# A change to a kernel

A Trainium2 kernel in raw Bass. Each change is traced through the code before it is run; then its result is given, and at the end why.

## The inputs

From the reference program:

~~~python
D_MODEL = 1024
BATCH = 1
SEQ = 1024
DEPTH = 2
D_MIX = D_MODEL
DN_HEADS = 4
DN_DK = 128
DN_DV = 128
DN_CONV = 4
DN_CHUNK = 64
DN_WIDTH = DN_HEADS * DN_DV
DN_KEY_WIDTH = DN_HEADS * DN_DK
GLA_HEADS = 4
GLA_DK = 64
GLA_DV = 128
GLA_GATE_RANK = 16
GLA_TAU = 16.0
GLA_CHUNK = 16
GLA_WIDTH = GLA_HEADS * GLA_DV
GLA_KEY_WIDTH = GLA_HEADS * GLA_DK
IN_SIZES = (DN_KEY_WIDTH, DN_KEY_WIDTH, DN_WIDTH,
            DN_WIDTH,
            DN_HEADS, DN_HEADS,
            GLA_KEY_WIDTH, GLA_KEY_WIDTH, GLA_WIDTH,
            GLA_WIDTH,
            GLA_GATE_RANK)
D_IN_PROJ = 3 * 512 + 512 + 4 + 4 + 256 + 256 + 512 + 512 + 16
DEEPNORM_ALPHA = (2.0 * DEPTH) ** 0.25
DEEPNORM_BETA = (8.0 * DEPTH) ** -0.25
NORM_EPS = 1e-6
GRID_W = 64
N_HEADS = 16
HEAD_DIM = D_MODEL // N_HEADS
NA_ROWS = 8
NA_COLS = 16
NA_QCOLS = NA_COLS
NA_KCOLS = 2 * NA_COLS
GQA_KV_HEADS = 4
GQA_GROUP = N_HEADS // GQA_KV_HEADS
Q_BLOCK = 128
ROPE_THETA = 10000.0
N_GROUPS = 4
TOP_K = 2
def setup_inputs(seed=0):
    out = dict(first_inputs(seed))
    for name, value in second_inputs(seed + 1).items():
        if name != "x":
            out[name + "_2"] = value
    return out
def setup_inputs(seed=0):
    import zlib
    import numpy as np
    out = dict(_drawn_inputs(seed))
    spreads = {}
    factors = {'gla_gate_b': 3.873,
     'dn_norm_g': 7.421,
     'gla_norm_g': 6.919,
     'ada_b_2': 4.082,
     'na_rpb_2': 8.0,
     'gqa_q_norm_2': 33.707,
     'gqa_k_norm_2': 28.215,
     'moe_b_group_2': 8.0,
     'moe_b_expert_2': 6.409}
    for name, (base, spread) in spreads.items():
        noise = np.random.default_rng([zlib.crc32(name.encode()), seed]).standard_normal(out[name].shape)
        drawn = base * np.exp(spread * noise) if base else spread * noise
        out[name] = __import__('jax').numpy.asarray(drawn.astype(out[name].dtype))
    for name, factor in factors.items():
        out[name] = (out[name] * factor).astype(out[name].dtype)
    return out
~~~

## The kernel

This version passes the check below. Parts that the changes do not touch are left out, as marked.

~~~python
import itertools
import numpy as np
import concourse.bass as bass
from concourse import mybir
F32 = mybir.dt.float32
I32 = mybir.dt.int32
ALU = mybir.AluOpType
ACT = mybir.ActivationFunctionType
AX = mybir.AxisListType
P = 128
SEQ = 1024
D = 1024
NT = SEQ // P
NK = D // P
# ... lines 15 to 18 left out
DN_HEADS, GLA_HEADS, DN_DK, GLA_DK, GLA_DV, RANK = 4, 4, 128, 64, 128, 16
# ... lines 20 to 27 left out
LEVELS = [1, 2, 4, 8, 16, 32, 64]
# ... lines 29 to 65 left out
class Steps:
    def __init__(self, engine, semaphore):
        self.engine, self.semaphore, self.count = engine, semaphore, 0
    def settle(self, instruction):
        self.count += 1
        instruction.then_inc(self.semaphore, 1)
        self.engine.wait_ge(self.semaphore, self.count)
def make_memory(nc):
    def sb(name, shape, dt=F32):
        return nc.alloc_sbuf_tensor("sb_" + name, shape, dt)
    m = Places()
    m.sem = {name: nc.alloc_semaphore(name) for name in SEMAPHORES}
# ... lines 78 to 80 left out
    m.pool_dma = [{name: nc.alloc_semaphore(f"{name}_{l}") for name in
# ... lines 82 to 84 left out
    m.ps = nc.alloc_psum_tensor("ps", [P, 8, HALF], F32)
# ... lines 86 to 89 left out
    m.work = sb("work", [P, 20 * SEQ])
    return m
def ident(m, n=P):
    return m.const[0:n, K_IDENT:K_IDENT + n]
def ones(m, rows=P):
    return m.const[0:rows, K_ONES:K_ONES + P]
def banks(m, b, rows=P):
    return m.ps[0:rows, b:b + 2, :].rearrange("p b n -> p (b n)")
def chunks(ap):
    return ap.rearrange("p (c n) -> p c n", n=P)
def spread(ap, n):
    return ap.unsqueeze(2).to_broadcast([ap.shape[0], ap.shape[1], n])
def each_chunk(ap, c=NT):
    return ap.unsqueeze(1).to_broadcast([ap.shape[0], c, ap.shape[1]])
# ... lines 104 to 118 left out
def load_columns(engine, dst, w, column, n, semaphore):
    engine.dma_start(dst, w[:, bass.ds(column, n)].rearrange("(k p) n -> p k n", p=P)).then_inc(semaphore, 16)
def more_memory(nc, m):
    def sb(name, shape, dt=F32):
        return nc.alloc_sbuf_tensor("sb_" + name, shape, dt)
    m.rows = sb("rows", [P, SEQ])
    m.a_log, m.dt_bias = sb("a_log", [36, 1]), sb("dt_bias", [36, 1])
    m.gate_w2 = sb("gate_w2", [64 + RANK, GLA_HEADS * GLA_DK])
    m.g_dram = nc.dram_tensor("scratch_g", [DEPTH, 8, SEQ], F32, kind="Internal").ap()
    m.x_dram = nc.dram_tensor("scratch_x", [SEQ, D], F32, kind="Internal").ap()
    m.one, m.eps6, m.eps5 = sb("one", [P, 1]), sb("eps6", [P, 1]), sb("eps5", [P, 1])
    m.conv, m.G_col, m.beta_col = sb("conv", [P, 52]), sb("G_col", [P, 4, NT]), sb("beta_col", [P, 4, NT])
    m.dn_g, m.gla_g, m.gate_b = m.conv[:, 48:49], m.conv[:, 49:50], m.conv[:, 50:52]
    m.cols, m.cols2 = sb("cols", [P, 64]), sb("cols2", [P, 64])
    m.stats, m.moments = sb("stats", [P, 2, 2, 6]), sb("moments", [P, NT, 2])
# ... lines 134 to 142 stand in the diff
    m.acc_dram = nc.dram_tensor("scratch_acc", [DEPTH, 6, P, D], F32, kind="Internal").ap()
    m.state, m.c_cols = sb("state", [P, 2, P]), sb("c_cols", [P, NK])
    m.v_tok = sb("v_tok", [P, 2, NT * HD])
def constants_stage(nc, m):
# ... lines 147 to 153 left out
DELTA, GATED = "delta", "gated"
# ... lines 155 to 162 left out
MOD_PAIRS = (0, 1, 2, 3, 4, 6)
# ... lines 164 to 167 left out
def piece_places():
    place, used = {}, {6: 0, 7: 0}
    for job, kind in enumerate(JOBS):
        for name, bank in DELTA_PIECES if kind == DELTA else GATED_PIECES:
# ... lines 172 to 175 left out
    for _ in range(n):
# ... lines 177 to 181 left out
def halves(ap):
    return [ap[:, half * HALF:(half + 1) * HALF] for half in range(2)]
SUB = P // 2
def diagonal(ap, block):
    rows = slice(block * SUB, (block + 1) * SUB)
# ... lines 187 to 192 left out
def hybrid_buffers(m):
    b = Places()
    unit = [m.work[:, n * SEQ:(n + 1) * SEQ] for n in range(20)]
# ... lines 196 to 199 left out
    b.X, b.XT, b.BT, b.T1 = unit[15], unit[16], unit[17:19], unit[19]
# ... lines 201 to 223 left out
ACT_SLOTS = {None: MOD_SLOTS, DELTA: {2: "k0", 3: "k1", 4: "decay", 5: "q1", 6: "squares", "u": "v1", "a0": "root", "a3": "z0", "end": "z1"},
             GATED: {2: "gate", 3: "k1", 4: "q0", 5: "q1", 6: "zA1", "u": "zB0", "a0": "zB1", "a2": "vA0", "a4": "vA1",
                     "a6": "vB0", "end": "vB1"}}
FIRST_GATED_SLOTS = {1: "k0", **ACT_SLOTS[GATED]}
DVE_SLOTS = {DELTA: {3: "k", 5: "q", "u": "v", "b1": "norm_k", "a2": "norm_q", "a3": "kk0", "a4": "kk1", "b4": "v_tok0",
                     "a5": "v_tok1", "a6": "k_tok0", "b6": "k_tok1", "a7": "qk0", "end": "qk1"},
             GATED: {0: "gate1", 1: "gate", 3: "B"}, None: {}}
POOL_SLOTS = {DELTA: {2: "difference", 3: "least", 5: "beta", 6: "upper"}, GATED: {}, None: {}}
def hybrid_stage(nc, m, l, a):
    s, b, place = m.sem, hybrid_buffers(m), piece_places()
# ... lines 234 to 240 left out
    convolved, silued, squared, rooted, normed = (s[f"signal_{n}"] for n in range(20, 25))
    least, decayed = s["signal_25"], s["signal_26"]
    xt_first, first_turned, x_first = s["signal_28"], s["signal_29"], s["signal_30"]
    b_ready, t_ready, t_copied, p_ready, x_ready, inverted, x_turned, xt_ready = (s[f"signal_{n}"] for n in range(31, 39))
# ... lines 245 to 263 left out
        bank, n = place[job, name]
# ... lines 265 to 267 left out
        bank, n = place[job, name]
# ... lines 269 to 273 left out
    with nc.Block() as block:
        @block.sync
        def _(sp):
# ... lines 277 to 321 left out
            for job, kind in enumerate(JOBS[1:], 1):
                before = job - 1
                pairs = iter(range(len(MOD_PAIRS) * (job - 2), len(MOD_PAIRS) * (job - 1)) if job >= 2 else ())
# ... lines 325 to 360 left out
        def _(pe):
# ... lines 362 to 509 left out
            def norm_sums(job):
                first = norms_before[job]
# ... lines 512 to 698 left out
        def _(act):
# ... lines 700 to 790 left out
            def norm_roots(job):
                first = norms_before[job]
# ... lines 793 to 800 left out
            def delta_body(j, work):
                slot = FIRST_GATED_SLOTS if kind_after(j) == GATED else ACT_SLOTS[kind_after(j)]
# ... lines 803 to 836 left out
            def gated_body(j, work):
                slot = ACT_SLOTS[kind_after(j)]
# ... lines 839 to 884 left out
            first = prologue(0)
# ... lines 886 to 894 left out
        def _(pool):
# ... lines 896 to 928 left out
            for j, kind in enumerate(JOBS):
                if kind == DELTA:
                    work, slot = prologue(j + 1), POOL_SLOTS[kind_after(j)]
# ... lines 932 to 947 left out
        def _(dve):
# ... lines 949 to 1024 left out
            def mix(job):
                first, g = norms_before[job], job - DN_HEADS
# ... lines 1027 to 1046 left out
            def delta_body(j, work):
                slot = DVE_SLOTS[kind_after(j)]
# ... lines 1049 to 1083 left out
            def gated_body(j, work):
                slot = DVE_SLOTS[kind_after(j)]
                g = j - DN_HEADS
                B, q, k = b.g_B[g], b.g_q[g], b.g_k[g]
                def exponent(n):
                    size = 2 * LEVELS[n]
                    blocks = B.rearrange("p (b n) -> p b n", n=size)
                    middle = blocks[:, :, LEVELS[n] - 1:LEVELS[n]].to_broadcast([P, SEQ // size, size])
# ... lines 1092 to 1097 left out
                def take(i, half):
                    n = 2 * i + half
                    column = K_LEVEL + (i - 1) * P if i else K_IDENT
                    mask = m.const[:, column:column + P].bitcast(I32).unsqueeze(1).to_broadcast([P, 4, P])
                    dve.wait_ge(a_ready, 16 * g + n + 1)
                    for head in range(2):
                        if n >= 2:
                            dve.wait_ge(a_taken, 32 * g + 2 * (n - 2) + head + 1)
                        dve.copy_predicated(chunks(halves(b.attn[head])[half]), mask,
                                            chunks(m.ps[:, 2 * (n % 3) + head, :])).then_inc(a_taken, 1)
# ... lines 1108 to 1165 left out
            first = prologue(0)
# ... lines 1167 to 1180 left out
    for dst, src in rows:
# ... lines 1182 to 1186 left out
def out_stage(nc, m, ln_g, ln_b, eps, gate=None, modulate=None, x_store=None, background=None, begun=0):
    s = m.sem
    unit = [m.work[:, n * SEQ:(n + 1) * SEQ] for n in range(20)]
    g_row, b_row, gate_row, scale_row, shift_row = unit[0:5]
# ... lines 1191 to 1193 left out
    order = (0, 4, 1, 5, 2, 6, 3, 7) if begun else range(NT)
# ... lines 1195 to 1197 left out
    with nc.Block() as block:
# ... lines 1199 to 1208 left out
        def _(pe):
# ... lines 1210 to 1219 left out
            for n, t in enumerate(order):
                if n >= 3:
                    pe.wait_ge(y_taken, n - 2)
                first = 0 if t == 0 else begun if t in part_of else 0
# ... lines 1224 to 1258 left out
        def _(dve):
            dve.memset(unit[14], 0.0).then_inc(s["dve_done"], 1)
            if gate is not None:
                dve.wait_ge(gate_loaded, 16)
                dve.tensor_scalar(gate_row, gate_row, 1.0, None, ALU.add).then_inc(gate_ready, 1)
                dve.wait_ge(gate_ready, 1)
            for n, t in enumerate(order):
# ... lines 1266 to 1270 left out
                if gate is not None:
                    dve.tensor_tensor(y[n % 2], y_t, gate_row, ALU.mult).then_inc(y_gated, 1)
# ... lines 1273 to 1288 left out
                dve.scalar_tensor_tensor(x, x, m.moments[:, t, 0:1], g_row, ALU.subtract, ALU.mult).then_inc(centred, 1)
# ... lines 1290 to 1304 left out
GRID = 64
NA_RHO = 14
def relative_bias(sp, m, a):
    s = m.sem
    rows = m.work[0:120, 14 * SEQ:14 * SEQ + 2 * P].rearrange("p (j n) -> p j n", j=2)
# ... lines 1310 to 1313 left out
    with sp.Fori(0, GRID) as i:
        dst = m.bias_dram[bass.ds((GRID - 1) - i, 1), :, :]
        sp.dma_start(dst.rearrange("a (j p) k -> p (a j) k", p=120),
                     rows[:, :, bass.ds(i, GRID)]).then_inc(s["stored"], 16)
    sp.wait_ge(s["stored"], 16 * GRID)
# ... lines 1319 to 1327 stand in the diff
def neighbourhood_window(t):
    return min(max(2 * t - 4, 0), 8), 9 if 2 <= t <= 5 else 8
def neighbourhood_stage(nc, m, a):
    s = m.sem
    loaded = s["loaded_a"], s["loaded_b"], s["loaded_c"]
# ... lines 1333 to 1335 left out
    pairs, count = D // P, NA_STEPS
    w = [m.work[:, j * SEQ:(j + 1) * SEQ].rearrange("p (k n) -> p k n", k=NK) for j in range(3)]
    q, kT, v = ([m.work[:, (3 + 2 * j + n) * SEQ:(4 + 2 * j + n) * SEQ] for n in range(2)] for j in range(3))
    at = [9 * SEQ]
    def take(n):
        at[0] += n
        return m.work[:, at[0] - n:at[0]]
# ... lines 1343 to 1355 left out
    with nc.Block() as block:
        @block.sync
        def _(sp):
# ... lines 1359 to 1377 left out
            sp.wait_ge(projected, PIECES * pairs)
            load_out_weights(sp, m, a["na_w_o_2"][0], s["stored"])
            sp.wait_ge(s["stored"], 16 * (NK // 2))
        @block.tensor
        def _(pe):
            def project(pair):
                for j in range(PIECES):
# ... lines 1385 to 1387 left out
                    if j % 2 == 0:
                        pe.wait_ge(loaded[j // 2], 16 * (pair + 1))
# ... lines 1390 to 1407 left out
            def scores(i):
                pair, t = divmod(i, NT)
                first, rows = neighbourhood_window(t)
# ... lines 1411 to 1414 left out
                def part(head, b, start, n):
# ... lines 1416 to 1445 left out
            def weigh(i):
                pair, t = divmod(i, NT)
                first, rows = neighbourhood_window(t)
# ... lines 1449 to 1512 left out
        def _(dve):
# ... lines 1514 to 1524 left out
            def add_bias(i):
                pair, t = divmod(i, NT)
                first, rows = neighbourhood_window(t)
# ... lines 1528 to 1572 left out
KV_HEADS, GROUP = 4, 4
# ... lines 1574 to 1587 left out
def group_buffers(m):
    at, b = [0], Places()
    def take(n):
        at[0] += n
        return m.work[:, at[0] - n:at[0]]
# ... lines 1593 to 1600 left out
    b.part = [b.scratch[:, n * 320:(n + 1) * 320].rearrange("p (t h d) -> p t h d", t=half_tiles, h=n_norm)
              for n in range(4)]
# ... lines 1603 to 1606 left out
    for (dst, col, n), semaphore in zip(((slice(0, 4 * HD), g * 4 * HD, 4 * HD),
                                         (slice(4 * HD, 5 * HD), g * HD + D, HD),
                                         (slice(5 * HD, 6 * HD), g * HD + (D + KV_HEADS * HD), HD)), semaphores):
        load_columns(sp, w[:, :, dst], weights, col, n, semaphore)
def grouped_query_stage(nc, m, a):
    s = m.sem
    loaded, tables = s["loaded_a"], s["loaded_b"]
# ... lines 1614 to 1618 left out
    w, raw, scratch, square, part, q, k2, prob, probT = (b.w, b.raw, b.scratch, b.square, b.part, b.q, b.k2, b.prob, b.probT)
# ... lines 1620 to 1628 left out
    with nc.Block() as block:
# ... lines 1630 to 1719 left out
        def _(act):
            def evict(g, n):
# ... lines 1722 to 1733 left out
                else:
                    half, j = divmod(n - NT, 3)
                    dst = q[g % 2][j] if j < 2 else k2[g % 2]
# ... lines 1737 to 1763 left out
            for i in range(count):
                g, n = divmod(i, 16)
                more = g + 1 < KV_HEADS
# ... lines 1767 to 1812 left out
        def _(dve):
# ... lines 1814 to 1849 left out
            for i in range(count):
# ... lines 1851 to 1860 left out
                if g + 1 < KV_HEADS and n in GQA_ROOTS:
                    sum_squares(g + 1, GQA_ROOTS.index(n))
                if i:
                    finish(i - 1)
            finish(count - 1)
    end_stage(nc, m)
def pieces_done(units):
# ... lines 1868 to 1880 stand in the diff
    g_row, b_row, gate_row, scale_row, shift_row = unit[0:5]
    y, h, x_g_row, x_b_row = unit[5:7], unit[7:9], unit[9], unit[10]
    NL = N_GROUPS + N_EXPERTS
    early, late = [11 * SEQ], [0]
    def take(at, *shape):
        n = int(np.prod(shape))
        view = m.work[:, at[0]:at[0] + n]
        at[0] += n
        assert at[0] <= (12 if at is early else 5) * SEQ
        return view.rearrange("p (a b) -> p a b", b=shape[1]) if len(shape) == 2 else view
    w, bias, tokens_i, tokens, e_iota = (take(early, NK, NL), take(early, NL), take(early, NT).bitcast(I32), take(early, NT),
                                         take(early, N_EXPERTS))
    cum = take(early, NT + 1, N_EXPERTS)
    logits, diff, key_g, onehot_g = take(late, NT, NL), *(take(late, NT, N_GROUPS) for _ in range(3))
    top_g, g_id, first, prob, den = (take(late, NT, 1) for _ in range(5))
    prod, chosen, key = take(late, NT * N_EXPERTS), take(late, NT, PER_GROUP), take(late, NT, PER_GROUP)
    top_e, e_loc, e2 = take(late, NT, 2), take(late, NT, 2), take(late, NT, 1)
# ... lines 1898 to 1906 stand in the diff
    (y_ready, y_gated, y_taken, stats_ready, var_ready, ln_ready, root_ready, centred, x_done, scaled, h_done, turned,
     copied, h_stored, gate_ready, x_scaled, x_ready, logits_ready, hot_ready, ranked, exp_in, exp_out, placed, slots_summed,
     slots_ready, tokens_made) = (s[f"signal_{n}"] for n in range(26))
    rows_loaded, gate_loaded, shift_loaded, x_rows_loaded = s["loaded_a"], s["loaded_b"], s["loaded_c"], s["loaded_d"]
    w_loaded, bias_loaded, expert_loaded = s["loaded_e"], s["prefetched"], s["stored"]
    gathered = m.pool_dma[l]["gathered_a"]
    with nc.Block() as block:
        @block.sync
        def _(sp):
# ... lines 1916 to 1929 left out
            for t in range(NT):
# ... lines 1931 to 1934 left out
                sp.dma_start(m.h_dram[t * P:(t + 1) * P, :], h[t % 2]).then_inc(h_stored, 16)
# ... lines 1936 to 1985 left out
        def _(act):
            def copy_out(t):
                for half in range(2):
                    act.wait_ge(turned, 2 * t + half + 1)
                    act.copy(m.mixT[:, 4 * half:4 * half + 4, t * P:(t + 1) * P],
                             chunks(m.ps[:, 6 + half, :])).then_inc(copied, 1)
# ... lines 1992 to 2001 left out
            for n, part in enumerate((diff, e2)):
                act.wait_ge(exp_in, n + 1)
                act.activation(part, part, ACT.Exp).then_inc(exp_out, 1)
        @block.gpsimd
        def _(pool):
            pool.iota(tokens_i, pattern=[[P, NT]], base=0, channel_multiplier=1).then_inc(tokens_made, 1)
# ... lines 2008 to 2020 stand in the diff
            dve.wait_ge(gate_loaded, 16)
            dve.tensor_scalar(gate_row, gate_row, 1.0, None, ALU.add).then_inc(gate_ready, 1)
            dve.wait_ge(gate_ready, 1)
            if x_affine is not None:
                dve.wait_ge(x_rows_loaded, 32)
            for t in range(NT):
# ... lines 2027 to 2033 left out
                dve.tensor_tensor(y[t % 2], banks(m, 2 * (t % 2)), gate_row, ALU.mult).then_inc(y_gated, 1)
# ... lines 2035 to 2046 left out
                dve.scalar_tensor_tensor(x, x, m.moments[:, t, 0:1], g_row, ALU.subtract, ALU.mult).then_inc(centred, 1)
# ... lines 2048 to 2070 left out
            dve.tensor_tensor(diff, group_logits, top_g.to_broadcast([P, NT, N_GROUPS]), ALU.subtract).then_inc(exp_in, 1)
# ... lines 2072 to 2084 left out
            dve.tensor_tensor(e2, top_e[:, :, 1:2], top_e[:, :, 0:1], ALU.subtract).then_inc(exp_in, 1)
# ... lines 2086 to 2094 left out
            dve.tensor_reduce(prob, diff, AX.X, ALU.add)
            do(dve.tensor_scalar(den, e2, 1.0, None, ALU.add))
            do(dve.tensor_tensor(den, den, prob, ALU.mult))
            do(dve.reciprocal(first, den))
# ... lines 2099 to 2126 stand in the diff
            for half in range(2):
                dve.tensor_tensor(places[:, half * NT:(half + 1) * NT, :], each_chunk(iota),
                                  spread(place[:, half * NT:(half + 1) * NT], P), ALU.is_equal).then_inc(placed, 1)
            do(dve.scalar_tensor_tensor(dest, place, float(N_BLOCKS), slot, ALU.mult, ALU.add))
# ... lines 2131 to 2136 stand in the diff
            do(dve.tensor_scalar(ids, ids, float(N_EXPERTS - 1), None, ALU.min))
            dve.tensor_copy(m.overflow[:, 0:OVERFLOW], ids)
            dve.tensor_copy(m.overflow[:, OVERFLOW:OVERFLOW + 1], ends[:, N_EXPERTS - 1:N_EXPERTS])
    end_stage(nc, m)
    m.xT, m.mixT = m.mixT, m.xT
def expert_buffers(m, turned_place, other_place):
# ... lines 2143 to 2157 stand in the diff
    for dst, name, semaphore in zip((buffers.gate_up[n][:, 0, :, :], buffers.gate_up[n][:, 1, :, :], buffers.down[n]),
                                    ("gate", "up", "down"), (semaphores[0], semaphores[0], semaphores[1])):
# ... lines 2160 to 2178 stand in the diff
            pe.wait_ge(*gathered(n))
            if n:
                pe.wait_ge(x_copied, 2 * n)
# ... lines 2182 to 2188 stand in the diff
                pe.wait_ge(x_copied, 2 * (n + 1))
                if n >= 2:
                    pe.wait_ge(multiplied, n - 1)
                if loaded(n, 0):
                    pe.wait_ge(*loaded(n, 0))
            for k in range(NK):
                for j in range(QUARTERS):
# ... lines 2196 to 2208 stand in the diff
            pe.wait_ge(h_copied, n + 1)
            if n:
# ... lines 2211 to 2217 stand in the diff
                                         b.down[n % 2][:, k, j * 2 * P:(j + 1) * 2 * P],
# ... lines 2219 to 2225 stand in the diff
        for n in range(n_blocks):
            if n + 1 < n_blocks:
                product(n + 1, 0)
            turn_h(n)
            if n + 1 < n_blocks:
                product(n + 1, 1)
# ... lines 2232 to 2250 stand in the diff
            copy_x(1)
        for n in range(n_blocks):
# ... lines 2253 to 2259 stand in the diff
                silu(n + 1)
    @block.vector
# ... lines 2262 to 2277 stand in the diff
            copy_x(1)
            dve.wait_ge(s["loaded_c"], 16 * QUARTERS)
            dve.tensor_scalar(b.gate_row, b.gate_row, 1.0, None, ALU.add).then_inc(s["dve_done"], 1)
            dve.wait_ge(s["dve_done"], 1)
        for n in range(n_blocks):
            if n + 2 < n_blocks:
                copy_x(n + 2)
# ... lines 2285 to 2295 stand in the diff
    stored = s["stored"], s["prefetched"]
    with nc.Block() as block:
# ... lines 2298 to 2307 stand in the diff
                    sp.dma_start(b.gate_up[n % 2][:, part, :, :], source(n, name)).then_inc(loads[n % 2][0], 16)
            def load_down(n):
                sp.dma_start(b.down[n % 2], source(n, "down")).then_inc(loads[n % 2][1], 16)
            load_down(1)
            for j in range(QUARTERS):
                sp.dma_start(b.gate_row[j * STRIP:(j + 1) * STRIP, :],
                             gate[j * 2 * P:(j + 1) * 2 * P].partition_broadcast(STRIP)).then_inc(s["loaded_c"], 16)
            load_rows(sp, list(zip(b.ln_rows, ln_rows)), s["loaded_e"])
            sp.wait_ge(up_ready, 1)
            load_gate_up(2)
            for n in range(N_FIXED):
                if n + 3 < N_FIXED:
                    sp.wait_ge(up_ready, n + 2)
                    load_gate_up(n + 3)
                sp.wait_ge(y_ready, n + 1)
# ... lines 2323 to 2329 stand in the diff
                sp.wait_ge(s["loaded_e"], 16 * len(ln_rows))
        @block.gpsimd
        def _(pool):
# ... lines 2333 to 2345 stand in the diff
    with nc.Fori(0, OVERFLOW - later) as o:
        with nc.If(overflow_blocks > o + later):
            with nc.Block() as block:
                @block.sync
                def _(sp):
                    expert = sp.value_load(m.overflow[0:1, bass.ds(o + later, 1)], min_val=0, max_val=N_EXPERTS - 1)
                    load_expert(sp, m, a, l, b, 0, expert, loads[0])
                    sp.wait_ge(y_copied, 1)
                    store_rows(sp, b.y[0], y_blocks[:, bass.ds(o + N_FIXED, 1), :], s["stored"])
                    sp.wait_ge(s["stored"], 16 * QUARTERS)
                @block.gpsimd
                def _(pool):
# ... lines 2358 to 2367 stand in the diff
    s = m.sem
    unit = [m.work[:, n * SEQ:(n + 1) * SEQ] for n in range(20)]
    y = [[unit[2 * n + c] for c in range(2)] for n in range(4)]
    g_row, b_row = expert_buffers(m, m.xT, m.mixT).ln_rows
# ... lines 2372 to 2375 left out
    x_sum, square_sum, scrap = m.cols[:, 16:24], m.cols[:, 24:32], unit[11]
    columns_loaded = s["loaded_a"]
    gathered = [m.pool_dma[l][name] for name in ("combined_a", "combined_b", "combined_c", "combined_d")]
    first_loaded = s["loaded_b"], s["loaded_c"], s["loaded_d"]
    with nc.Block() as block:
        @block.sync
        def _(sp):
            if columns is not None:
                for dst, src in zip((ln_g, ln_b, shift, scale), columns):
                    sp.dma_start(dst, src.rearrange("(k p) -> p k", p=P), allow_slow_non_contiguous=True).then_inc(
# ... lines 2386 to 2388 left out
                for loaded in first_loaded:
                    sp.wait_ge(loaded, 16)
# ... lines 2391 to 2396 left out
        def _(pool):
            for t in range(NT):
                if t >= 4:
                    pool.wait_ge(x_mixed, t - 3)
                for c in range(TOP_K):
                    pool.indirect_dma_start(y[t % 4][c], None, m.y_dram, bass.IndirectOffsetOnAxis(
                        m.dest[:, c, t:t + 1], 0)).then_inc(gathered[t % 4], 16)
        @block.tensor
        def _(pe):
# ... lines 2406 to 2417 left out
            def begin_projection(n):
                for loaded in first_loaded:
                    pe.wait_ge(loaded, 16)
# ... lines 2421 to 2435 left out
        def _(act):
            def weigh(t):
                act.wait_ge(gathered[t % 4], 32 * (t // 4 + 1))
                act.activation(y[t % 4][0], y[t % 4][0], ACT.Copy, scale=m.gates[:, t, 0:1]).then_inc(weighted, 1)
            def copy_out(pair):
                act.wait_ge(turned, 2 * pair + 2)
                act.wait_ge(columns_ready, 1)
                for k in range(NK // 2):
                    dst, src = turned_out(k, pair)
# ... lines 2445 to 2478 left out
        def _(dve):
# ... lines 2480 to 2507 left out
            def copy_out(pair):
                dve.wait_ge(turned, 2 * pair + 2)
                for k in range(NK // 2, NK):
                    dst, src = turned_out(k, pair)
# ... lines 2512 to 2583 left out
~~~

## The check

Each version is built for the chip and then run in the instruction-level simulator with its race detector on. The run must end, and the outputs must be finite and agree with the reference within bounds. A version can fail by a data race, a semaphore race, a deadlock, NaN or inf, wrong values, a read of memory that it has not written, or a refusal by the build. The simulator fills memory that was never written with NaN and refuses most reads of bytes that still belong to an earlier tile.

## Change 1, to the kernel above

~~~diff
--- before.py
+++ after.py
@@ -134,9 +134,10 @@
     m.mods = nc.dram_tensor("scratch_mods", [DEPTH, 6 * D], F32, kind="Internal").ap()
     m.gates, m.dest = sb("gates", [P, NT, TOP_K]), sb("dest", [P, TOP_K, NT], I32)
     m.overflow, m.slots = sb("overflow", [P, OVERFLOW + 1], I32), sb("slots", [P, N_BLOCKS], I32)
+    m.expert_of = sb("expert_of", [P, 1], I32)
     m.index = sb("index", [P, 2], I32)
     m.h_dram = nc.dram_tensor("scratch_h", [SEQ, D], F32, kind="Internal").ap()
-    m.y_dram = nc.dram_tensor("scratch_y", [CAP * N_BLOCKS, D], F32, kind="Internal").ap()
+    m.y_dram = nc.dram_tensor("scratch_y", [P * N_BLOCKS, D], F32, kind="Internal").ap()
     m.bias_dram = nc.dram_tensor("scratch_bias", [64, 240, 64], F32, kind="Internal").ap()
     m.spare = sb("spare", [P, 3 * HALF + 2 * HD + 512])
     m.turned, m.rope_gain = m.spare[:, 0:3 * HALF], m.spare[:, 3 * HALF:]
@@ -1319,9 +1320,9 @@
 def clear_overflow(sp, m):
     s = m.sem
     sp.wait_ge(s["dve_done"], 1)
-    y_blocks = m.y_dram.rearrange("(p b) d -> p b d", p=CAP)
+    y_blocks = m.y_dram.rearrange("(p b) d -> p b d", p=P)
     for b in range(N_EXPERTS, N_BLOCKS):
-        sp.dma_start(y_blocks[:, b, :], m.work[0:CAP, 14 * SEQ:15 * SEQ]).then_inc(s["stored"], 16)
+        sp.dma_start(y_blocks[:, b, :], m.work[:, 14 * SEQ:15 * SEQ]).then_inc(s["stored"], 16)
     sp.wait_ge(s["stored"], 16 * OVERFLOW)
 NA_STEPS = NT * (D // P)
 PIECES = 6
@@ -1868,13 +1869,30 @@
     return units // 4 if units <= 4 * NT else min(NT + units - 4 * NT, GQA_PIECES)
 N_GROUPS, PER_GROUP, N_EXPERTS, D_EXPERT, TOP_K = 4, 8, 32, 512, 2
 STRIP = 32
-STRIPS = 3
-CAP = STRIPS * STRIP
 QUARTERS = P // STRIP
-OVERFLOW = SEQ * TOP_K // CAP
+N_FIRST = 2
+WIDE_BLOCKS, MIDDLE_BLOCKS = 8, 20
+OVERFLOW = 20
 N_BLOCKS = N_EXPERTS + OVERFLOW
+N_FIXED = N_EXPERTS + 1
 ID_SHIFT = 64
-ROUND = 1.5 * 2.0 ** 23
+ROUND_TO_P = 1.5 * 2.0 ** 23 * P
+ROUND_TO_SHIFT = 1.5 * 2.0 ** 23 * ID_SHIFT
+def strips_of(block):
+    return 4 - (block >= WIDE_BLOCKS) - (block >= MIDDLE_BLOCKS) if block < N_EXPERTS else 4
+def rows_of(block):
+    return strips_of(block) * STRIP
+def blocks_in_turn():
+    wide = [N_EXPERTS, *range(N_FIRST, WIDE_BLOCKS)]
+    middle, narrow = list(range(WIDE_BLOCKS, MIDDLE_BLOCKS)), list(range(MIDDLE_BLOCKS, N_EXPERTS))
+    order, strips = list(range(N_FIRST)), 4 * N_FIRST
+    while wide or middle or narrow:
+        ahead = strips - 3 * len(order)
+        of = narrow if ahead > 0 and len(narrow) > 1 else wide or middle or narrow if ahead < 0 else middle or wide or narrow
+        order.append(of.pop(0))
+        strips += strips_of(order[-1])
+    return order
+TURNS = blocks_in_turn()
 def out_route_stage(nc, m, l, a, ln_g, ln_b, gate, modulate, x_affine=None):
     s = m.sem
     unit = [m.work[:, n * SEQ:(n + 1) * SEQ] for n in range(20)]
@@ -1898,9 +1916,11 @@
     pairs = TOP_K * NT
     e_id, rank, over_q, start, over, slot, place, dest = (take(late, pairs) for _ in range(8))
     hot, chosen_hot, both = take(late, pairs, N_EXPERTS), take(late, pairs, N_EXPERTS), take(late, NT, N_EXPERTS)
-    more, ends, starts = (take(late, N_EXPERTS) for _ in range(3))
+    more, ends, starts, counts, at_block, spare_e = (take(late, N_EXPERTS) for _ in range(6))
+    at_choice, spare_c = (take(late, pairs) for _ in range(2))
+    larger, before = take(late, N_EXPERTS, N_EXPERTS), take(early, N_EXPERTS)
     blocks = take(late, pairs, N_BLOCKS)
-    compare, ids = take(late, OVERFLOW, N_EXPERTS), take(late, OVERFLOW)
+    compare, ids = larger[:, 0:OVERFLOW, :], take(late, OVERFLOW)
     places = m.work[:, 5 * SEQ:5 * SEQ + pairs * P].rearrange("p (a b) -> p a b", b=P)
     iota = m.const[:, K_IOTA:K_IOTA + P]
     experts = expert_buffers(m, m.mixT, m.xT)
@@ -2008,13 +2028,16 @@
             pool.wait_ge(slots_ready, 1)
             pool.wait_ge(h_stored, 16 * NT)
             pool.indirect_dma_start(experts.x[0], None, m.h_dram,
-                                    bass.IndirectOffsetOnAxis(m.slots[0:CAP, 0:1], 0)).then_inc(gathered, 16)
+                                    bass.IndirectOffsetOnAxis(m.slots[:, 0:1], 0)).then_inc(gathered, 16)
             pool.wait_ge(gathered, 16)
         @block.vector
         def _(dve):
             st = Steps(dve, s["dve_step"])
             do = st.settle
             dve.memset(cum[:, 0, :], 0.0)
+            dve.tensor_scalar(before, iota[:, 0:N_EXPERTS], -1.0, float(ID_SHIFT - 1), ALU.mult, ALU.add)
+            dve.memset(before[:, 0:1], 2.0 ** 22)
+            dve.memset(before[:, 1:N_FIRST], 2.0 ** 21)
             dve.tensor_scalar(e_iota, iota[:, 0:N_EXPERTS], float(ID_SHIFT * (PER_GROUP + 1)), None, ALU.subtract)
             dve.wait_ge(tokens_made, 1)
             dve.tensor_copy(tokens, tokens_i)
@@ -2099,28 +2122,43 @@
             dve.tensor_copy(m.gates[:, :, 0:1], first)
             do(dve.tensor_tensor(m.gates[:, :, 1:2], first, e2, ALU.mult))
             def full_blocks(dst, x):
-                do(dve.tensor_scalar(dst, x, CAP / 2 - 0.5, 1.0 / CAP, ALU.subtract, ALU.mult))
-                do(dve.tensor_scalar(dst, dst, ROUND, None, ALU.add))
-                do(dve.tensor_scalar(dst, dst, ROUND, None, ALU.subtract))
+                do(dve.tensor_scalar(dst, x, P / 2 - 0.5, ROUND_TO_P, ALU.subtract, ALU.add))
+                do(dve.tensor_scalar(dst, dst, ROUND_TO_P, 1.0 / P, ALU.subtract, ALU.mult))
+            def skip_places(dst, at, n, spare, least):
+                do(dve.tensor_scalar(spare, at, MIDDLE_BLOCKS - 0.5, None, ALU.is_gt))
+                do(dve.scalar_tensor_tensor(spare, at, WIDE_BLOCKS - 0.5, spare, ALU.is_gt, ALU.add))
+                do(dve.scalar_tensor_tensor(dst, spare, float(STRIP), n, ALU.mult, ALU.add))
+                do(dve.scalar_tensor_tensor(spare, dst, least - 0.5, spare, ALU.is_gt, ALU.mult))
+                do(dve.scalar_tensor_tensor(dst, spare, float(STRIP), n, ALU.mult, ALU.add))
             dve.wait_ge(ranked, 1)
             ranks = m.ps[:, 5, 0:NT * N_EXPERTS].rearrange("p (t n) -> p t n", t=NT)
-            do(dve.tensor_scalar(ends, m.ps[:, 5, NT * N_EXPERTS:(NT + 1) * N_EXPERTS], 1.0, None, ALU.subtract))
+            do(dve.tensor_copy(counts, m.ps[:, 5, NT * N_EXPERTS:(NT + 1) * N_EXPERTS]))
+            do(dve.scalar_tensor_tensor(ends, counts, float(ID_SHIFT), before, ALU.mult, ALU.add))
+            do(dve.tensor_tensor(larger, each_chunk(ends, N_EXPERTS), spread(ends, N_EXPERTS), ALU.is_gt))
+            do(dve.tensor_reduce(at_block.unsqueeze(2), larger, AX.X, ALU.add))
+            skip_places(ends, at_block, counts, spare_e, P + 1)
+            do(dve.tensor_scalar(ends, ends, 1.0, None, ALU.subtract))
             full_blocks(more, ends)
             do(dve.tensor_scalar(more, more, 0.0, None, ALU.max))
             do(dve.tensor_tensor_scan(ends, ones(m)[:, 0:N_EXPERTS], more, 0.0, ALU.mult, ALU.add))
             do(dve.tensor_tensor(starts, ends, more, ALU.subtract))
-            do(dve.scalar_tensor_tensor(starts, starts, float(N_EXPERTS - 1), iota[:, 0:N_EXPERTS], ALU.add, ALU.subtract))
+            do(dve.scalar_tensor_tensor(starts, starts, float(ID_SHIFT), at_block, ALU.mult, ALU.add))
             do(dve.tensor_tensor(chosen_hot.rearrange("p (t c) e -> p t c e", c=TOP_K), hot_4,
                                  ranks.unsqueeze(2).to_broadcast([P, NT, TOP_K, N_EXPERTS]), ALU.mult))
             do(dve.tensor_reduce(rank.unsqueeze(2), chosen_hot, AX.X, ALU.add))
             do(dve.tensor_tensor(chosen_hot, hot, each_chunk(starts, pairs), ALU.mult))
             do(dve.tensor_reduce(start.unsqueeze(2), chosen_hot, AX.X, ALU.add))
-            full_blocks(over_q, rank)
-            do(dve.scalar_tensor_tensor(place, over_q, -float(CAP), rank, ALU.mult, ALU.add))
+            do(dve.tensor_scalar(over, start, ID_SHIFT / 2 - 0.5, ROUND_TO_SHIFT, ALU.subtract, ALU.add))
+            do(dve.tensor_scalar(over, over, ROUND_TO_SHIFT, None, ALU.subtract))
+            do(dve.tensor_tensor(at_choice, start, over, ALU.subtract))
+            do(dve.scalar_tensor_tensor(start, over, 1.0 / ID_SHIFT, at_choice, ALU.mult, ALU.subtract))
+            skip_places(place, at_choice, rank, spare_c, P)
+            full_blocks(over_q, place)
+            do(dve.scalar_tensor_tensor(place, over_q, -float(P), place, ALU.mult, ALU.add))
             do(dve.tensor_scalar(over, over_q, 0.0, None, ALU.is_gt))
             do(dve.tensor_tensor(slot, over_q, start, ALU.add))
-            do(dve.tensor_tensor(slot, slot, over, ALU.mult))
-            do(dve.scalar_tensor_tensor(slot, e_id, float(ID_SHIFT * (PER_GROUP + 1)), slot, ALU.add, ALU.add))
+            do(dve.scalar_tensor_tensor(slot, slot, float(N_EXPERTS - 1), over, ALU.add, ALU.mult))
+            do(dve.tensor_tensor(slot, slot, at_choice, ALU.add))
             do(dve.tensor_tensor(blocks, each_chunk(iota[:, 0:N_BLOCKS], pairs), spread(slot, N_BLOCKS), ALU.is_equal))
             by_tile = blocks.rearrange("p (t c) b -> p t (c b)", c=TOP_K)
             do(dve.tensor_tensor(by_tile, by_tile, spread(tokens, TOP_K * N_BLOCKS), ALU.mult))
@@ -2131,6 +2169,9 @@
             dve.tensor_copy(m.dest[:], dest.rearrange("p (t c) -> p c t", c=TOP_K))
             dve.wait_ge(slots_summed, 1)
             dve.tensor_copy(m.slots[:], m.ps[:, 0, 0:N_BLOCKS]).then_inc(slots_ready, 1)
+            do(dve.scalar_tensor_tensor(spare_e, at_block, tokens[:, 0:1], iota[:, 0:N_EXPERTS], ALU.is_equal, ALU.mult))
+            do(dve.tensor_reduce(more[:, 0:1], spare_e, AX.X, ALU.add))
+            dve.tensor_copy(m.expert_of[:], more[:, 0:1])
             do(dve.tensor_tensor(compare, ends.unsqueeze(1).to_broadcast([P, OVERFLOW, N_EXPERTS]),
                                  spread(iota[:, 0:OVERFLOW], N_EXPERTS), ALU.is_le))
             do(dve.tensor_reduce(ids.unsqueeze(2), compare, AX.X, ALU.add))
@@ -2143,15 +2184,14 @@
     here, other, work = (t.rearrange("p a n -> p (a n)") for t in (turned_place[:], other_place[:], m.work[:].unsqueeze(1)))
     both = lambda v: v.rearrange("p (c k n) -> p c k n", c=2, n=D_EXPERT)
     k4 = lambda v: v.rearrange("p (k n) -> p k n", n=D)
-    strips = lambda v: v[:, 0:STRIPS * P].rearrange("p (g n) -> p g n", n=P)
     unit = [work[:, n * SEQ:(n + 1) * SEQ] for n in range(20)]
     b = Places()
     b.gate_up = [both(work[:, 12 * SEQ:20 * SEQ]), both(other)]
     b.down = [k4(here[:, 0:4 * SEQ]), k4(work[:, 0:4 * SEQ])]
-    b.x = [here[0:CAP, n * SEQ:(n + 1) * SEQ] for n in (4, 5)]
+    b.x = [here[:, n * SEQ:(n + 1) * SEQ] for n in (4, 5)]
     b.x_turned = [chunks(here[:, n * SEQ:(n + 1) * SEQ]) for n in (6, 7)]
-    b.act, b.act_turned = [strips(v) for v in halves(unit[4])], [strips(v) for v in halves(unit[5])]
-    b.y = [v[:, 0:STRIPS * 2 * P].rearrange("p (g n) -> p g n", n=2 * P) for v in unit[6:8]]
+    b.act, b.act_turned = [chunks(v) for v in halves(unit[4])], [chunks(v) for v in halves(unit[5])]
+    b.y = [v.rearrange("p (g n) -> p g n", n=2 * P) for v in unit[6:8]]
     b.gate_row, b.ln_rows = unit[8][:, 0:2 * P], unit[9:11]
     return b
 def load_expert(sp, m, a, l, buffers, n, expert, semaphores):
@@ -2160,19 +2200,20 @@
         sp.dma_start(dst, a[f"moe_w_{name}_2"][l, bass.ds(expert, 1)].rearrange("a (k p) n -> p (a k) n", p=P)).then_inc(
             semaphore, 16)
 def store_rows(sp, y, rows, semaphore):
+    strips = rows.shape[0] // STRIP
     for j in range(QUARTERS):
         at = slice(j * 2 * P, (j + 1) * 2 * P)
         sp.dma_start(rows[:, :, at].rearrange("(g i) a n -> i (a g) n", i=STRIP),
-                     y[j * STRIP:(j + 1) * STRIP, :, :]).then_inc(semaphore, 16)
-def expert_engines(nc, m, block, b, n_blocks, loaded, gathered):
+                     y[j * STRIP:(j + 1) * STRIP, 0:strips, :]).then_inc(semaphore, 16)
+def expert_engines(nc, m, block, b, strips, loaded, gathered):
     s = m.sem
     x_turned, x_copied, up_ready, silued, multiplied, y_ready, y_copied = (s[f"signal_{n}"] for n in range(7))
     h_turned, h_copied = s["signal_11"], s["signal_12"]
     stored = s["stored"], s["prefetched"]
     tile = [slice(j * STRIP, (j + 1) * STRIP) for j in range(QUARTERS)]
+    n_blocks = len(strips)
     def strip_sums(bank, rows=slice(0, P)):
-        return m.ps[rows, bank:bank + 2, :].rearrange("p b n -> p (b n)")[:, 0:STRIPS * 2 * P].rearrange(
-            "p (g n) -> p g n", n=2 * P)
+        return m.ps[rows, bank:bank + 2, :].rearrange("p b (g n) -> p (b g) n", n=2 * P)
     @block.tensor
     def _(pe):
         def turn_x(n):
@@ -2182,7 +2223,8 @@
             if n >= 2:
                 pe.wait_ge(h_copied, n - 1)
             for k in range(NK):
-                last = pe.transpose(banks(m, 0)[:, k * P:k * P + CAP], b.x[n % 2][:, k * P:(k + 1) * P], ident(m, CAP))
+                rows = strips[n] * STRIP
+                last = pe.transpose(banks(m, 0)[:, k * P:k * P + rows], b.x[n % 2][0:rows, k * P:(k + 1) * P], ident(m, rows))
             last.then_inc(x_turned, 1)
         def product(n, g):
             if g == 0:
@@ -2196,13 +2238,13 @@
                     last = pe.matmul(strip_sums(2 + 2 * (n % 2), tile[j])[:, g, :],
                                      b.x_turned[n % 2][:, k, g * STRIP:(g + 1) * STRIP],
                                      b.gate_up[n % 2][:, :, k, j * P:(j + 1) * P], start=(k == 0), stop=(k == NK - 1))
-            if g == STRIPS - 1:
+            if g == strips[n] - 1:
                 last.then_inc(up_ready, 1)
         def turn_h(n):
             pe.wait_ge(multiplied, n + 1)
             if n + 1 < n_blocks:
                 pe.wait_ge(x_copied, 2 * (n + 2))
-            for g in range(STRIPS):
+            for g in range(strips[n]):
                 last = pe.transpose(m.ps[:, 0, g * P:(g + 1) * P], b.act[n % 2][:, g, :], ident(m))
             last.then_inc(h_turned, 1)
         def down(n):
@@ -2211,7 +2253,7 @@
                 pe.wait_ge(y_copied, n)
             if loaded(n, 1):
                 pe.wait_ge(*loaded(n, 1))
-            for g in range(STRIPS):
+            for g in range(strips[n]):
                 for k in range(QUARTERS):
                     for j in range(QUARTERS):
                         last = pe.matmul(strip_sums(6, tile[j])[:, g, :], b.act_turned[n % 2][:, g, tile[k]],
@@ -2219,7 +2261,7 @@
                                          start=(k == 0), stop=(k == QUARTERS - 1))
             last.then_inc(y_ready, 1)
         turn_x(0)
-        for g in range(STRIPS):
+        for g in range(strips[0]):
             product(0, g)
         if n_blocks > 1:
             turn_x(1)
@@ -2232,19 +2274,20 @@
             if n + 2 < n_blocks:
                 turn_x(n + 2)
             if n + 1 < n_blocks:
-                for g in range(2, STRIPS):
+                for g in range(2, strips[n + 1]):
                     product(n + 1, g)
             down(n)
     @block.scalar
     def _(act):
         def copy_x(n):
             act.wait_ge(x_turned, n + 1)
-            act.copy(b.x_turned[n % 2][:, 0:4, 0:CAP], chunks(m.ps[:, 0, :])[:, :, 0:CAP]).then_inc(x_copied, 1)
+            rows = strips[n] * STRIP
+            act.copy(b.x_turned[n % 2][:, 0:4, 0:rows], chunks(m.ps[:, 0, :])[:, :, 0:rows]).then_inc(x_copied, 1)
         def silu(n):
             act.wait_ge(up_ready, n + 1)
             if n >= 2:
                 act.wait_ge(h_turned, n - 1)
-            act.activation(b.act[n % 2], strip_sums(2 + 2 * (n % 2))[:, :, 0:P], ACT.Silu).then_inc(silued, 1)
+            act.activation(b.act[n % 2][:, 0:strips[n], :], strip_sums(2 + 2 * (n % 2))[:, 0:strips[n], 0:P], ACT.Silu).then_inc(silued, 1)
         copy_x(0)
         silu(0)
         if n_blocks > 1:
@@ -2253,7 +2296,7 @@
             act.wait_ge(h_turned, n + 1)
             if n >= 2:
                 act.wait_ge(y_ready, n - 1)
-            act.copy(b.act_turned[n % 2], chunks(m.ps[:, 0, 0:STRIPS * P])).then_inc(h_copied, 1)
+            act.copy(b.act_turned[n % 2][:, 0:strips[n], :], chunks(m.ps[:, 0, :])[:, 0:strips[n], :]).then_inc(h_copied, 1)
             if n + 2 < n_blocks:
                 copy_x(n + 2)
             if n + 1 < n_blocks:
@@ -2262,16 +2305,18 @@
     def _(dve):
         def copy_x(n):
             dve.wait_ge(x_turned, n + 1)
-            dve.tensor_copy(b.x_turned[n % 2][:, 4:8, 0:CAP], chunks(m.ps[:, 1, :])[:, :, 0:CAP]).then_inc(x_copied, 1)
+            rows = strips[n] * STRIP
+            dve.tensor_copy(b.x_turned[n % 2][:, 4:8, 0:rows], chunks(m.ps[:, 1, :])[:, :, 0:rows]).then_inc(x_copied, 1)
         def take(n):
             dve.wait_ge(y_ready, n + 1)
             if n >= 2:
                 dve.wait_ge(stored[n % 2], 16 * QUARTERS * (n // 2))
-            dve.tensor_tensor(b.y[n % 2], strip_sums(6), each_chunk(b.gate_row, STRIPS), ALU.mult).then_inc(y_copied, 1)
+            dve.tensor_tensor(b.y[n % 2][:, 0:strips[n], :], strip_sums(6)[:, 0:strips[n], :],
+                              each_chunk(b.gate_row, strips[n]), ALU.mult).then_inc(y_copied, 1)
         def multiply(n):
             dve.wait_ge(silued, n + 1)
-            dve.tensor_tensor(b.act[n % 2], b.act[n % 2], strip_sums(2 + 2 * (n % 2))[:, :, P:2 * P],
-                              ALU.mult).then_inc(multiplied, 1)
+            act = b.act[n % 2][:, 0:strips[n], :]
+            dve.tensor_tensor(act, act, strip_sums(2 + 2 * (n % 2))[:, 0:strips[n], P:2 * P], ALU.mult).then_inc(multiplied, 1)
         copy_x(0)
         multiply(0)
         if n_blocks > 1:
@@ -2285,11 +2330,10 @@
             if n + 1 < n_blocks:
                 multiply(n + 1)
             take(n)
-N_FIXED = N_EXPERTS + 4
 def experts_stage(nc, m, a, l, gate, ln_rows=()):
     s = m.sem
     b = expert_buffers(m, m.xT, m.mixT)
-    y_blocks = m.y_dram.rearrange("(p b) d -> p b d", p=CAP)
+    y_blocks = m.y_dram.rearrange("(p b) d -> p b d", p=P)
     x_turned, up_ready, y_ready, y_copied, tokens_ready = (s[f"signal_{n}"] for n in (0, 2, 5, 6, 7))
     gathered = (m.pool_dma[l]["gathered_a"], m.pool_dma[l]["gathered_b"])
     loads = [[s["loaded_a"], s["loaded_b"]], [s[f"signal_{n}"] for n in (8, 9)]]
@@ -2298,10 +2342,11 @@
         @block.sync
         def _(sp):
             def source(n, name):
-                w = a[f"moe_w_{name}_2"]
-                if n < N_EXPERTS:
-                    return w[l, n].rearrange("(k p) n -> p k n", p=P)
-                expert = sp.value_load(m.overflow[0:1, n - N_EXPERTS:n - N_EXPERTS + 1], min_val=0, max_val=N_EXPERTS - 1)
+                w, at = a[f"moe_w_{name}_2"], TURNS[n]
+                if at < N_FIRST:
+                    return w[l, at].rearrange("(k p) n -> p k n", p=P)
+                place = m.expert_of[at:at + 1, 0:1] if at < N_EXPERTS else m.overflow[0:1, 0:1]
+                expert = sp.value_load(place, min_val=0, max_val=N_EXPERTS - 1)
                 return w[l, bass.ds(expert, 1)].rearrange("a (k p) n -> p (a k) n", p=P)
             def load_gate_up(n):
                 for part, name in enumerate(("gate", "up")):
@@ -2323,7 +2368,8 @@
                 if n + 2 < N_FIXED:
                     load_down(n + 2)
                 sp.wait_ge(y_copied, n + 1)
-                store_rows(sp, b.y[n % 2], y_blocks[:, n:n + 1, :], stored[n % 2])
+                at = TURNS[n]
+                store_rows(sp, b.y[n % 2], y_blocks[0:rows_of(at), at:at + 1, :], stored[n % 2])
             for n in range(2):
                 sp.wait_ge(stored[n], 16 * QUARTERS * ((N_FIXED + 1 - n) // 2))
             if ln_rows:
@@ -2333,13 +2379,14 @@
             for n in range(1, N_FIXED):
                 if n >= 2:
                     pool.wait_ge(x_turned, n - 1)
-                pool.indirect_dma_start(b.x[n % 2], None, m.h_dram,
-                                        bass.IndirectOffsetOnAxis(m.slots[0:CAP, n:n + 1], 0)).then_inc(gathered[n % 2], 16)
+                at, rows = TURNS[n], rows_of(TURNS[n])
+                pool.indirect_dma_start(b.x[n % 2][0:rows, :], None, m.h_dram, bass.IndirectOffsetOnAxis(
+                    m.slots[0:rows, at:at + 1], 0)).then_inc(gathered[n % 2], 16)
         def loaded(n, part):
             if part == 0:
                 return (loads[n % 2][0], 32 * (n // 2)) if n >= 2 else None
             return (loads[n % 2][1], 16 * ((n + 1) // 2)) if n else None
-        expert_engines(nc, m, block, b, N_FIXED, loaded, lambda n: (gathered[n % 2], 16 * (n // 2 + 1)))
+        expert_engines(nc, m, block, b, [strips_of(at) for at in TURNS], loaded, lambda n: (gathered[n % 2], 16 * (n // 2 + 1)))
     end_stage(nc, m)
     overflow_blocks = nc.values_load(m.overflow[0:1, OVERFLOW:OVERFLOW + 1], min_val=0, max_val=OVERFLOW)
     later = N_FIXED - N_EXPERTS
@@ -2358,10 +2405,10 @@
                     pool.tensor_copy(m.index[:, 0:1], m.slots[:, bass.ds(o + N_FIXED, 1)]).then_inc(s["pool_step"], 1)
                     pool.wait_ge(s["pool_step"], 1)
                     pool.indirect_dma_start(b.x[0], None, m.h_dram, bass.IndirectOffsetOnAxis(
-                        m.index[0:CAP, 0:1], 0)).then_inc(m.pool_dma[l]["gathered_more"], 16)
+                        m.index[:, 0:1], 0)).then_inc(m.pool_dma[l]["gathered_more"], 16)
                     pool.wait_ge(m.pool_dma[l]["gathered_more"], (o + 1) * 16)
                     pool.sem_inc(tokens_ready, 1)
-                expert_engines(nc, m, block, b, 1, lambda n, part: (loads[0][part], (32, 16)[part]),
+                expert_engines(nc, m, block, b, [4], lambda n, part: (loads[0][part], (32, 16)[part]),
                                lambda n: (tokens_ready, 1))
             end_stage(nc, m)
 def combine_stage(nc, m, l, columns=None, out=None, first_weights=None):
~~~

### Trace

1. Hunks in order.
 - Memory: `m.expert_of` [P,1] I32; `y_dram` has P*N_BLOCKS rows.
 - `clear_overflow`: 128 partitions.
 - Constants: OVERFLOW 20, N_BLOCKS 52, N_FIXED 33, variable strips, `TURNS`.
 - Route stage: `before`, `counts`, `at_block`, `larger` and others. `compare` aliases `larger`, the first gather takes 128 rows, and the slot arithmetic changes.
 - Expert buffers: full width.
 - `store_rows` and `expert_engines`: per-block strips over banks 0-7.
 - `experts_stage`: weights through `expert_of`, gathers and stores by `TURNS`. The overflow loop starts at block 33.

2. Turn order. Start is [0,1], 8 strips, ahead 2. Narrow 20 gives ahead 1, and narrow 21 gives 0. Then all twelve middle blocks 8..19 follow. Then 32 (4 strips) alternates with narrow 22, 2 with 23, and so on through seven wide blocks. Three narrow blocks remain and drain through the `or narrow` arms. The total is 2+2+12+14+3 = 33 = N_FIXED, each block once. `N_FIXED - N_EXPERTS` is 1, so the runtime loop covers 33..51.

3. Space in `late` (limit 5120). logits 288, three groups 96, five columns 40, prod 256, chosen and key 128, top_e/e_loc/e2 40: 848. Eight pairs vectors add 128: 976. hot, chosen_hot, both add 1280: 2256. Six 32-wide add 192: 2448. Two 16-wide: 2480. larger: 3504. blocks 832: 4336. ids: 4356. It fits. `early`: 288+36+8+8+32+288+32 = 692 of 1024.
 The tail now enters unit[4], `shift_row`, which the old 3893 elements did not reach. Could a shift read still be pending? `blocks` is written after `dve.wait_ge(ranked, 1)`, and ranks depend on logits of every h tile, hence on every finished shift. The intervening PE lines are left out, but data flow imposes that order.

4. Sort keys. `ends = counts*64 + before`, with before = 63-e, so ties are distinct. Experts 0 and 1 receive 2^22 and 2^21, above 1024*64+63. All sums are exact below 2^24. `larger[c,n]` is ends[n] > ends[c]; summed over n it gives a permutation 0..31 with experts 0 and 1 at places 0 and 1. That agrees with the fixed weights for turns 0 and 1.

5. Rounding. 1.5*2^30 has fp32 spacing 128. x=0..127 minus 63.5 stays inside ±64 and gives 0; x=128 gives 64.5, rounding to 128. x=-1 gives -1 after scaling, removed by the max. ROUND_TO_SHIFT has spacing 64, and 31.5 centres it. Both are right.

6. Skips, narrow block. Count 64: 128 is not above 128.5, ends 63, no overflow. Count 65: 129, ends 128, one block. Rank 63: 127 is not above 127.5, place 63. Rank 64: 128, over_q 1, place 0. Middle: count 96 stays, count 97 gives 129; rank 96 goes to 128. So no place falls on an unstored row.
 Slot: `start` becomes starts - at. With over 1 the result is over_q+starts-at+31+at = 32+starts for the first extra block. With over 0 it is at.

7. Is OVERFLOW 20 enough? A token has two distinct experts, so one expert has at most 1024 assignments: 7 extra blocks each, 14 for two. Twelve middle overflows need about 1940 assignments and leave no room for narrow ones. Eleven narrow overflows need 31*65 = 2015. Within 20 for these extremes.

8. Expert lookup. `(at_block == tokens[:,0:1]) * iota`, reduced, puts on partition p the expert at place p. `tokens[:,0]` is the partition number from the iota pattern. `more` is free after `starts`. `ids` counts ends ≤ o, the expert for block 32+o, and `compare` reuses `larger` only after its reduction, both under `do`. The copy to `expert_of` precedes the end of the stage, as does the copy to `overflow`.

9. `dve.tensor_scalar(before, ...)` is followed by `dve.memset(before[:, 0:1], 2.0 ** 22)` with no wait. Is this write over write a race? The Trainium skill's tensor engine page calls DVE strict FIFO, and its vector page shows only stale reads behind a write, not reversed writes. The first reader of `before` comes many `do` waits later. `copy_predicated` does wait on its own older write to `attn`, which hints that the detector may be strict, but that instruction also keeps unmasked destination values. This remains an open risk.

10. Expert PE, turn 0 (4 strips). x turns fill banks 0 and 1; product writes strips of 256 columns, two per bank, in banks 2-3. Turn 1 uses 4-5. Turn 2 (2 strips) waits `multiplied` 1 before bank 2. `start` at k=0 clears one quadrant's bits in a bank whose other strip is already complete, so no open sum is lost. For two strips, g=1 equals strips-1 and increments `up_ready`; the later range(2,2) is empty. Each `up_ready` fires once.
 `turn_h` with four strips fills bank 0 exactly and waits `x_copied` 2(n+2). `turn_x(n+2)` waits `h_copied` n+1. Bank 6-7 reuse waits `y_copied`. The last turn, 32 (2 strips), skips the n+1 branches.

11. Counts. Stores: even turns 0..32 are 17, and 64*(34//2) matches; odd 16, 64*(33//2) matches. Gate/up for n=32 waits 32*16, the sixteen even loads after the first. Down for n=31 waits 16*16.

12. Operands. Transpose of x [64,128] with a 64 identity writes 64 columns on 128 partitions, and the copies read only those columns. `b.y` takes 4*256 = 1024, its whole unit. act and act_turned take 512. The stored view for 64 rows has two strips and matches `y[..., 0:2, :]`.

13. Unwritten DRAM. Rows 96.. of middle blocks and 64.. of narrow blocks in `y_dram` are never written, where formerly every row was. Combine gathers only `m.dest` rows, and step 6 keeps those inside stored strips. A check that covered the whole source tensor would object; the printed lines do not show one. Clearing reads unit[14] on all partitions, after `dve.memset(unit[14], 0.0)` and `dve_done` 1. It waits 16*20 for 20 copies.

14. `sp.value_load` now runs for 31 turns, three times each, against twelve loads formerly. The Trainium skill does not say how many registers SP has or when they are freed. Another open risk at build, with no printed line that decides it.

15. Weighing. Block arithmetic, bank reuse, semaphore totals and space all close. The riskiest new access is the combine gather beside unwritten rows, closed by `skip_places(place, at_choice, rank, spare_c, P)`. The memset overlap and the register count are possible rather than certain faults. The forecast is a pass, with moderate confidence.

Verdict before the run: it passes the check (chance of passing: 66 in 100).

### Result

The version failed with a data race.

~~~text
RaceCondition: Single-core race (core 0)
WRITE(sb_work) without proper synchronization with prior op WRITE(sb_work) which is DVE instruction #1706, but this WRITE is only synchronized with DVE instructions through #1704.
Prior Instruction I-15639 : DVE TensorScalarPtr out=[dt.float32@sb_work_set+11924:[[20480, 128], [1, 32]]] in=[dt.float32@sb_const_set+2432:[[2633, 128], [1, 32]], -1, 63] op0=AluOpType.mult reverse0=False op1=AluOpType.add reverse1=False apply_transpose=False is_tensor_scalar_addr=False is_scalar_tensor_tensor=False is_tensor_tensor_scan=False negate_second_output=False 
Current Instruction I-15640 : DVE Memset out=[dt.float32@sb_work_set+11924:[[20480, 128], [1, 1]]] mode=Const constant=1249902592 
~~~

## Trying a fix

Step 9 named this as an open risk. The prior write, #1706, is its 32-column `tensor_scalar` into `before`; the current write is the one-column `memset` of 2.0 ** 22 (1249902592), synchronized only through #1704. Separate column ranges remove the overlap, including the second memset's.

~~~diff
--- before.py
+++ after.py
@@ -2036,5 +2036,5 @@
             do = st.settle
             dve.memset(cum[:, 0, :], 0.0)
-            dve.tensor_scalar(before, iota[:, 0:N_EXPERTS], -1.0, float(ID_SHIFT - 1), ALU.mult, ALU.add)
+            dve.tensor_scalar(before[:, N_FIRST:], iota[:, N_FIRST:N_EXPERTS], -1.0, float(ID_SHIFT - 1), ALU.mult, ALU.add)
             dve.memset(before[:, 0:1], 2.0 ** 22)
             dve.memset(before[:, 1:N_FIRST], 2.0 ** 21)
~~~

The three writes now cover columns 2 to 31, 0 and 1, so none overlaps, and their values are unchanged. The reader of `before` follows many `do` waits on later Vector instructions. No semaphore count or space total changes. The remaining risk is what the race hid: the combine gather reads `y_dram`, whose unused strips are never written, and a check of the whole source would refuse it. Chance of passing: 66 in 100.

The patched version passed the check.

The run confirms that disjoint columns are enough: `iota[:, N_FIRST:N_EXPERTS]` gives the same values, so the patch cures the fault with no added wait, and the change keeps all it set out to do. The risk over rows of `y_dram` left unwritten did not come true in this check. The patched version was not run on a chip. No other printed place shows the same slip.

## Why change 1 failed

The message shows the deciding rule: queue order on the Vector engine does not, for this checker, order two writes of the same bytes, so they need a completion wait or an explicit drain between them, or separate bytes. Before the change the buffer `before` did not exist, so neither did this pair of writes. Harm on a chip is unclear: the Trainium skill's VectorE page reports stale same-engine reads behind a write, a different hazard.

The trace in hindsight. Step 9 set strict FIFO, the lack of a measured reversed write and the later `do` waits against a race, and left the point open. The waits protect the first reader of `before`, not the overlapping writers. The printed `take` pointed the other way: for `n >= 2`, `dve.wait_ge(a_taken, ...)` stands before the `copy_predicated` that rewrites an `attn` half written by the same engine at `n - 2`, though that one also keeps unmasked values. Step 15 then called the overlap possible, although it lies on every schedule.

Step 7 is also loose. Places 0 and 1 are fixed and may be empty, so twelve middle overflows need 18*97 = 1746 assignments, leaving 302, enough for four narrow ones at 65: 16 extra blocks. Eleven narrow overflows need 29*65 = 1885, and twelve need 30*65 = 1950. These cases stay within 20, but "about 1940", "no room for narrow ones" and "31*65" were wrong. The step also left out mixes with wide blocks: six wide at 129, twelve middle at 97 and one narrow at 65 need 2003 assignments and 19 extra blocks, still within 20.

The pass of the patched version settles two open points for this check: the unwritten rows of step 13 were not refused, and the register loads of step 14 got through the build.

To carry over. When a raw kernel fills an SBUF buffer and then patches some of its columns on the same engine, look for a completion wait or an explicit drain between the two writes, or for column ranges that do not overlap. Waits that come later, before the first reader, do not order the writers for this checker.
